# A change to a kernel

A Trainium2 kernel in Tile for eight cores. Each change is traced through the code before it is run; then its result is given, and at the end why.

## The inputs

From the reference program:

~~~python
D_MODEL = 1024
BATCH = 1
SEQ = 1024
DEPTH = 2
CTX_LEN = 256
GRID_W = 64
ROPE_BASE = 10000.0
Q_BLOCK = 128
RMS_EPS = 1e-6
LN_EPS = 1e-5
A_WIDTH = 512
A_KERNEL = 31
B_HEADS = 4
B_HEAD_DIM = 64
B_V_DIM = 2 * B_HEAD_DIM
B_QK_COLS = B_HEADS * 2 * B_HEAD_DIM
B_WIDTH = B_HEADS * B_V_DIM
AB_IN = 2 * A_WIDTH + 2 * B_QK_COLS + B_WIDTH
AB_OUT = A_WIDTH + B_WIDTH
C_HEADS = 16
C_NOPE = 64
C_ROPE = 32
C_V = 64
C_Q_RANK = 768
C_KV_RANK = 256
C_IN = C_Q_RANK + C_KV_RANK + C_ROPE
FFN_HIDDEN = 2816
FFN_KERNEL = 3
N_EVEN = (DEPTH + 1) // 2
N_ODD = DEPTH // 2
kernel_name = 'hybrid_conv_diffattn_mla_dit_trunk'
_drawn_inputs = setup_float32
def setup_float32(seed: int = 0) -> dict:
    key = jax.random.key(0)
    ks = iter(jax.random.split(key, 40))
    def nrm(shape, scale):
        return jax.random.normal(next(ks), shape, jnp.float32) * scale
    def gain(shape):
        return 1.0 + nrm(shape, 0.05)
    D = D_MODEL
    F = FFN_HIDDEN
    return {
        'x': nrm((BATCH, SEQ, D), 1.0),
        'c': nrm((BATCH, D), 1.0),
        'ctx': nrm((BATCH, CTX_LEN, D), 1.0),
        'c_ctx': nrm((D,), 1.0),
        'ada_w': nrm((DEPTH, D, 6 * D), 0.5 * D ** -0.5),
        'ada_b': nrm((DEPTH, 6 * D), 0.02),
        'norm_mix_pre': gain((DEPTH, D)),
        'norm_mix_post': gain((DEPTH, D)),
        'norm_ffn_pre': gain((DEPTH, D)),
        'norm_ffn_post': gain((DEPTH, D)),
        'ffn_w_up': nrm((DEPTH, D, 2 * F), D ** -0.5),
        'ffn_conv_w': nrm((DEPTH, FFN_KERNEL, F), FFN_KERNEL ** -0.5),
        'ffn_conv_b': nrm((DEPTH, F), 0.02),
        'ffn_w_down': nrm((DEPTH, F, D), F ** -0.5),
        'ab_w_in': nrm((N_EVEN, D, AB_IN), D ** -0.5),
        'a_conv_w': nrm((N_EVEN, A_KERNEL, A_WIDTH), A_KERNEL ** -0.5),
        'a_conv_b': nrm((N_EVEN, A_WIDTH), 0.02),
        'a_ln_g': gain((N_EVEN, A_WIDTH)),
        'a_ln_b': nrm((N_EVEN, A_WIDTH), 0.02),
        'b_lambda': nrm((N_EVEN, 4, B_HEAD_DIM), 0.1),
        'b_subln': gain((N_EVEN, B_V_DIM)),
        'ab_w_out': nrm((N_EVEN, AB_OUT, D), AB_OUT ** -0.5),
        'c_w_in': nrm((N_ODD, D, C_IN), D ** -0.5),
        'c_q_norm': gain((N_ODD, C_Q_RANK)),
        'c_kv_norm': gain((N_ODD, C_KV_RANK)),
        'c_w_uq': nrm((N_ODD, C_Q_RANK, C_HEADS * (C_NOPE + C_ROPE)), C_Q_RANK ** -0.5),
        'c_w_ukv': nrm((N_ODD, C_KV_RANK, C_HEADS * (C_NOPE + C_V)), C_KV_RANK ** -0.5),
        'c_w_out': nrm((N_ODD, C_HEADS * C_V, D), (C_HEADS * C_V) ** -0.5),
    }
def setup_float32(seed=0):
    import zlib
    import numpy as np
    out = dict(_drawn_inputs(seed))
    spreads = {}
    factors = {'norm_mix_pre': 3.671,
     'norm_ffn_post': 2.856,
     'ffn_conv_b': 7.992,
     'a_conv_b': 7.653,
     'a_ln_g': 5.226,
     'a_ln_b': 8.0,
     'b_lambda': 7.274,
     'b_subln': 3.791,
     'c_q_norm': 8.0,
     'c_kv_norm': 3.805}
    for name, (base, spread) in spreads.items():
        noise = np.random.default_rng([zlib.crc32(name.encode()), seed]).standard_normal(out[name].shape)
        drawn = base * np.exp(spread * noise) if base else spread * noise
        out[name] = jnp.asarray(drawn.astype(out[name].dtype))
    for name, factor in factors.items():
        out[name] = (out[name] * factor).astype(out[name].dtype)
    return out
def setup_inputs():
    return {k: jnp.asarray(v).astype(jnp.bfloat16) for k, v in setup_float32(0).items()}
~~~

## The kernel

This version passes the check below. Parts that the changes do not touch are left out, as marked.

~~~python
import numpy as np
import concourse.bass as bass
import concourse.tile as tile
# ... lines 4 to 9 stand in the diff
P = 128
GROUPS = [list(range(8))]
RMS_EPS = 1e-6
LN_EPS = 1e-5
LAMBDA_INIT = 0.2
def input_shard_spec():
    return {"ada_w": (None, None, ("core_a", "core_b", "hbm"))}
def rope_tables(dim, pos_rows, pos_cols):
    half = dim // 4
    inv = 10000.0 ** (-np.arange(half, dtype=np.float64) / half)
    ar = inv[:, None] * pos_rows[None, :]
    ac = inv[:, None] * pos_cols[None, :]
    ang = np.concatenate([ar, ar, ac, ac], axis=0)
    return np.cos(ang).astype(np.float32), np.sin(ang).astype(np.float32)
def rot_matrix(dim):
    half = dim // 4
    m = np.zeros((dim, dim), np.float32)
# ... lines 27 to 43 left out
    r0[64:, 64:] = rot_matrix(64)
    r1 = np.zeros((128, 32), np.float32)
    r1[64:96] = rot_matrix(32)
    cst = nc.inline_tensor(np.concatenate([np.eye(128, dtype=np.float32), r0, r1], 1), name="csts")
    em = np.ones((8, 2), np.float32)
    em[0, 0] = 0.0
    em[7, 1] = 0.0
    emt = nc.inline_tensor(em, name="edge_mask")
    from contextlib import ExitStack
    with ExitStack() as es:
        body(tc, nc, ins, out, pid, tab0, tab1, cst, emt, es)
def body(tc, nc, ins, out, pid, tab0, tab1, cst, emt, es):
    cp = es.enter_context(tc.sbuf_pool(name="cp", bufs=1))
    wp = es.enter_context(tc.sbuf_pool(name="wp", bufs=7))
    pp = es.enter_context(tc.psum_pool(name="pp", bufs=2))
    uid = [0]
    def nm(s):
# ... lines 61 to 71 stand in the diff
    def act(o, i, f, **k):
        nc.scalar.activation(o, i, f, **k)
    def coll(outt, send, pattern, key):
        with tc.collective(replica_groups=GROUPS, shared_outs=[outt], sems=1) as cc:
            (recv,) = cc.sems
            kw = {key: pattern}
            inc = cc.remote_dma_broadcast_einops(outt, send, remote_sem=recv, **kw)
            cc.wait_inc(recv, 16, acquire=[outt])
    cstf = cp.tile([P, 288], F32, name="cstf")
# ... lines 81 to 90 stand in the diff
    onesf = cp.tile([P, 128], F32, name="onesf")
    nc.vector.memset(onesf[:], 1.0)
    crow = cp.tile([16, 128], BF, name="crow")
    nc.scalar.dma_start(out=crow[0:8, :], in_=ins["c"][0, :].rearrange("(a b) -> a b", b=128))
    nc.scalar.dma_start(out=crow[8:16, :], in_=ins["c_ctx"][:].rearrange("(a b) -> a b", b=128))
    NV = 768
    ada_slots = []
    for l in range(2):
        pair = []
        for h in range(2):
            w = wslot()
            v = w[:, 0:4 * NV].rearrange("p (k n) -> p k n", n=NV)
            pair.append((w, v))
        ada_slots.append(pair)
    def load_ada(l):
        src = ins["ada_w"][l].rearrange("(h k p) n -> h p k n", p=128, h=2)
        for h in range(2):
            nc.sync.dma_start(out=ada_slots[l][h][1], in_=src[h])
    load_ada(0)
    vrow = cp.tile([P, 4, 128], BF, name="vrow")
    nc.vector.memset(vrow[:], 0.0)
    lrow = cp.tile([16, 64], BF, name="lrow")
# ... lines 113 to 123 left out
    vload("qn", 1, 77, ins["c_q_norm"][0].rearrange("(a b) -> a b", b=128), 6)
# ... lines 125 to 130 left out
    VOFF["acw"] = 128 + 86
# ... lines 132 to 135 left out
    edge = cp.tile([P, 2], F32, name="edge")
    nc.gpsimd.dma_start(out=edge[:], in_=emt[bass.ds(pid, 1), :].to_broadcast([P, 2]))
    pb_cm = tc.sbuf_pool(name="pb", bufs=1)
    pb = pb_cm.__enter__()
    pa_cm = tc.sbuf_pool(name="pa", bufs=1)
    pa = pa_cm.__enter__()
    win = pa.tile([P, 8, 384], BF, name="win")
    wsrc = ins["ab_w_in"][0].rearrange("(k p) n -> p k n", p=128)
    xt_tiles = []
    for i in range(10):
        t = pa.tile([P, 1024], BF, tag="xt", bufs=4, name=nm("xt"))
        src = ins["ctx"][0, i * 128:(i + 1) * 128, :] if i < 2 else ins["x"][0, (i - 2) * 128:(i - 1) * 128, :]
        nc.sync.dma_start(out=t[:], in_=src)
        xt_tiles.append(t)
# ... lines 150 to 153 left out
    rope = pa.tile([P, 2, 1024], F32, name="rope")
    nc.sync.dma_start(out=rope[:], in_=tab0[:])
    C0 = 166
    xres = cp.tile([P, 8, C0], F32, name="xres")
    xa = pa.tile([P, 1024], BF, name="xa")
    xb = pa.tile([38, 1024], BF, name="xb")
# ... lines 160 to 165 left out
    cT = cp.tile([P, 2, 8], BF, name="cT")
    pt = ps_t(BF)
    nc.tensor.transpose(pt[:, 0:16], crow[:, :], ident[0:16, 0:16])
    csig = cp.tile([P, 16], F32, name="csig")
    act(csig[:], pt[:, 0:16], ACTF.Sigmoid)
    nc.vector.tensor_tensor(cT[:].rearrange("p a b -> p (a b)"), pt[:, 0:16], csig[:], op=ALU.mult)
    vT = cp.tile([P, 512], F32, name="vT")
    pt = ps_t(BF)
    for t in range(4):
        nc.tensor.transpose(pt[:, t * 128:(t + 1) * 128], vrow[:, t, :], ident)
    nc.vector.tensor_copy(vT[:], pt[:, 0:512])
    lT = cp.tile([64, 16], F32, name="lT")
    pt = ps_t(BF)
    nc.tensor.transpose(pt[0:64, 0:16], lrow[:, :], ident[0:16, 0:16])
    nc.vector.tensor_copy(lT[:], pt[0:64, 0:16])
    def vcol(key, i=0, n=1):
        o = VOFF[key] + i
        return vT[:, o:o + n]
    mods = []
    def do_ada(l):
        ps = ps_o()
        for j in range(6):
            for k in range(8):
                nc.tensor.matmul(ps[:, 2 * j:2 * j + 2], lhsT=ada_slots[l][k // 4][1][:, k % 4, j * 128:(j + 1) * 128],
                                 rhs=cT[:, :, k], start=(k == 0), stop=(k == 7))
        send = cp.tile([P, 12], F32, name=f"adas{l}")
        nc.vector.tensor_copy(send[:], ps[:, 0:12])
        raw = cp.tile([P, 8, 12], F32, name=f"adar{l}")
        coll(raw[:], send[:], "R p f -> S p R f", "repeat")
        mod = cp.tile([P, 48, 2], F32, name=f"mod{l}")
        nc.vector.tensor_tensor(mod[:], raw[:].rearrange("p r (j v) -> p (r j) v", v=2),
                                vcol("ada_b", l * 48, 48).unsqueeze(2).to_broadcast([P, 48, 2]), op=ALU.add)
        d = {"mod": mod}
        for nme, m, g, plus in (("s1", 1, "mix_pre", 1.0), ("g1", 2, "mix_post", 0.0), ("s2", 4, "ffn_pre", 1.0), ("g2", 5, "ffn_post", 0.0)):
            t = cp.tile([P, 8, 2], F32, name=f"{nme}_{l}")
            nc.vector.scalar_tensor_tensor(t[:], mod[:, m * 8:m * 8 + 8, :], plus, vcol(g, l * 8, 8).unsqueeze(2).to_broadcast([P, 8, 2]),
                                           op0=ALU.add, op1=ALU.mult)
            d[nme] = t
        d["b1"] = mod[:, 0:8, :]
        d["b2"] = mod[:, 24:32, :]
# ... lines 206 to 212 stand in the diff
    nc.vector.memset(mhalf[:], -0.5)
    for i in range(10):
        xt = xt_tiles[i]
        junk = pa.tile([P, 1024], BF, tag="junk", bufs=2, name=nm("junk"))
        if i % 2 == 0:
            act(junk[:], xt[:], ACTF.Square, accum_out=ssq[:, i:i + 1])
        else:
            nc.vector.scalar_tensor_tensor(junk[:], xt[:], 1.0, xt[:], op0=ALU.mult, op1=ALU.mult, accum_out=ssq[:, i:i + 1])
        nc.vector.tensor_scalar(rst[:, i:i + 1], ssq[:, i:i + 1], 1.0 / 1024, RMS_EPS, op0=ALU.mult, op1=ALU.add)
        nc.gpsimd.tensor_tensor(rst[:, i:i + 1], rst[:, i:i + 1], mhalf[:, 0:1], op=ALU.pow)
        xn = pa.tile([P, 1024], BF, tag="xn", bufs=2, name=nm("xn"))
        nc.vector.tensor_scalar(xn[:], xt[:], rst[:, i:i + 1], None, op0=ALU.mult)
        pt = ps_t(BF)
        for k in range(8):
            nc.tensor.transpose(pt[:, k * 128:(k + 1) * 128], xn[:, k * 128:(k + 1) * 128], ident)
        dst = hxT[:, :, i * 128:(i + 1) * 128]
        srcp = pt[:].rearrange("p (k t) -> p k t", t=128)
        if i % 2 == 0:
# ... lines 231 to 239 stand in the diff
    for k in range(8):
        nc.vector.tensor_scalar(wc[:, k, :], win[:, k, :], M0["s1"][:, k, 1:2], None, op0=ALU.mult)
    pbias = ps_o()
    for ci, cs in enumerate((0, 256)):
# ... lines 244 to 250 stand in the diff
        for k in range(8):
            nc.tensor.matmul(pvb[:, v * 128:(v + 1) * 128], lhsT=b1b[:, k, v:v + 1].to_broadcast([P, 128]), rhs=win[:, k, 128:256],
                             start=(k == 0), stop=(k == 7))
    nc.vector.tensor_copy(vbias[:].rearrange("p a b -> p (a b)"), pvb[:, 0:256])
    pt = ps_t(BF)
    for k in range(8):
        nc.tensor.transpose(pt[:, k * 128:(k + 1) * 128], xa[:, k * 128:(k + 1) * 128], ident)
    nc.vector.tensor_copy(xres[:, :, 2:130], pt[:].rearrange("p (k t) -> p k t", t=128))
    pt = ps_t(BF)
    for k in range(8):
        nc.tensor.transpose(pt[:, k * 38:(k + 1) * 38], xb[:, k * 128:(k + 1) * 128], ident[0:38, 0:38])
    pv = pt[:, 0:304].rearrange("p (k t) -> p k t", t=38)
# ... lines 263 to 269 stand in the diff
        for k in range(8):
            nc.tensor.matmul(ps[:, 0:n], lhsT=w[:, k, 256:384], rhs=hxT[:, k, c0:c0 + n], start=(k == 0), stop=(k == 7))
        sg = pa.tile([64, 512], F32, tag="sg", bufs=2, name=nm("sg"))
        act(sg[:, 0:n], ps[64:128, 0:n], ACTF.Sigmoid, bias=qab[64:128, 1, v:v + 1])
        def glu(dst, a, b):
            nc.vector.scalar_tensor_tensor(dst, ps[0:64, a:b], qab[0:64, 1, v:v + 1], sg[:, a:b], op0=ALU.add, op1=ALU.mult)
        if c0 == 0:
            glu(u[0:64, 557:557 + 143], 0, 143)
            glu(u[64:128, 542:542 + 143], 113, 256)
        elif c0 == 256:
            glu(u[0:64, 15:527], 0, 512)
            glu(u[64:128, 0:15], 497, 512)
# ... lines 282 to 300 stand in the diff
            tb = pa.tile([P, 512], F32, tag="tb", bufs=2, name=nm("tb"))
            rc = rope[:, 0, c0 - 256:c0 - 256 + 512]
            rs = rope[:, 1, c0 - 256:c0 - 256 + 512]
            nc.gpsimd.tensor_tensor(ta[:], raw[:], rc, op=ALU.mult)
# ... lines 305 to 311 stand in the diff
        ps = ps_o()
        for k in range(8):
            nc.tensor.matmul(ps[:, 0:128], lhsT=hxT[:, k, i * 128:(i + 1) * 128], rhs=w[:, k, 128:256], start=(k == 0), stop=(k == 7))
        nc.vector.tensor_tensor(va[:, i, 0:128], ps[:, 0:128], vbias[:, v, :], op=ALU.add)
# ... lines 316 to 326 stand in the diff
    def conv_x():
        ps = ps_mm()
        for t in range(31):
            nc.tensor.matmul(ps[:], lhsT=diag[:, t, :], rhs=u[:, t:t + 512], start=(t == 0), stop=(t == 30))
        for h in range(2):
            act(usend[:, 4 * h:4 * h + 4, 2:130], ps[64 * h:64 * h + 64, :].rearrange("p (a b) -> p a b", b=128),
                ACTF.Identity, bias=acb[64 * h:64 * h + 64])
    def conv_c():
        ps = ps_mm()
        for t in range(31):
            nc.tensor.matmul(ps[:, 0:128], lhsT=diag[:, t, :], rhs=u[:, 542 + t:542 + t + 128], start=(t == 0), stop=(t == 30))
        for h in range(2):
            act(usend[:, 4 * h:4 * h + 4, 133:165], ps[64 * h:64 * h + 64, 0:128].rearrange("p (a b) -> p a b", b=32),
                ACTF.Identity, bias=acb[64 * h:64 * h + 64])
    def halos(t):
        nc.gpsimd.tensor_copy(t[:, 1:8, 0:2], t[:, 0:7, 128:130])
# ... lines 343 to 404 stand in the diff
        for a in range(0, kts, per):
            m = min(per, kts - a)
            w = wslot()
            v = w[:, 0:m * n].rearrange("p (k n) -> p k n", n=n)
            nc.sync.dma_start(out=v, in_=src[:, a:a + m, :])
            tiles.append(v)
        return lambda k: tiles[k // per][:, k % per, :]
    def load_up(l):
        src = ins["ffn_w_up"][l].rearrange("(k p) n -> p k n", p=128)
        ch = {}
        for c in range(6):
            n = 512 if c < 5 else 256
            for s in range(2):
                w = wslot()
                v = w[:, 0:8 * n].rearrange("p (k n) -> p k n", n=n)
                nc.sync.dma_start(out=v, in_=src[:, :, s * 2816 + c * 512:s * 2816 + c * 512 + n])
# ... lines 421 to 428 left out
    def rstd_from(pool, ps, C, inv_n, eps):
        r = pool.tile([P, C], F32, tag="rstd", bufs=2, name=nm("rstd"))
        nc.vector.tensor_scalar(r[:], ps, inv_n, eps, op0=ALU.mult, op1=ALU.add)
        act(r[:], r[:], ACTF.Ln)
        act(r[:], r[:], ACTF.Exp, scale=-0.5)
        return r
    def post_norm(pool, C, segs_, mm_emit, g, resid):
        yg = pool.tile([P, 8, C], F32, tag="yg", name=nm("yg"))
        sq = pool.tile([P, 8, C], BF, tag="sq", bufs=2, name=nm("sq"))
        st = ps_t()
        for m in range(8):
            ps = mm_emit(m)
            act(sq[:, m, :], ps, ACTF.Square)
# ... lines 442 to 447 left out
            e.tensor_tensor(yg[:, a:b, :], yg[:, a:b, :], r[:].unsqueeze(1).to_broadcast([P, b - a, C]), op=ALU.mult)
            e.tensor_tensor(resid[:, a:b, :], resid[:, a:b, :], yg[:, a:b, :], op=ALU.add)
    def pre_norm(pool, C, segs_, s, b_, resid, h):
        sq = pool.tile([P, 8, C], BF, tag="sq", bufs=2, name=nm("sq"))
        st = ps_t()
        for a, b in ((0, 3), (3, 5), (5, 8)):
            act(sq[:, a:b, :], resid[:, a:b, :], ACTF.Square)
        for m in range(8):
            nc.tensor.matmul(st[:, 0:C], lhsT=ones[:], rhs=sq[:, m, :], start=(m == 0), stop=(m == 7))
        r = rstd_from(pool, st[:, 0:C], C, 1.0 / 1024, RMS_EPS)
        t = pool.tile([P, 8, C], F32, tag="yg", name=nm("pn"))
        for a, b, e in ((0, 3, nc.vector), (3, 5, nc.gpsimd), (5, 8, nc.vector)):
            e.tensor_tensor(t[:, a:b, :], resid[:, a:b, :], r[:].unsqueeze(1).to_broadcast([P, b - a, C]), op=ALU.mult)
            for k in range(a, b):
                for c, d, v in segs_:
                    nc.vector.tensor_scalar(h[:, k, c:d], t[:, k, c:d], s[:, k, v:v + 1], b_[:, k, v:v + 1], op0=ALU.mult, op1=ALU.add)
# ... lines 464 to 470 stand in the diff
            gt = ps[:, 256:256 + C]
            a = pool.tile([P, C - 2], F32, tag="cva", bufs=3, name=nm("cva"))
            act(a[:], gt[:, 1:C - 1], ACTF.Identity, scale=vcol(cw, 22 + j), bias=vcol("cb", cb + j))
            nc.vector.scalar_tensor_tensor(a[:], gt[:, 0:C - 2], vcol(cw, j), a[:], op0=ALU.mult, op1=ALU.add)
# ... lines 475 to 481 stand in the diff
    for r in range(8):
        nc.tensor.matmul(stm[0:64, 0:C0], lhsT=ones[0:64, 0:64], rhs=urecv[:, r, :], start=(r == 0), stop=(r == 7))
    for r in range(8):
        nc.tensor.matmul(stm[0:64, 256:256 + C0], lhsT=ones[0:64, 0:64], rhs=usq[:, r, :], start=(r == 0), stop=(r == 7))
    mu = pm.tile([64, C0], F32, name="mu")
    nc.vector.tensor_scalar(mu[:], stm[0:64, 0:C0], 1.0 / 512, None, op0=ALU.mult)
    var = pm.tile([64, C0], F32, name="var")
    nc.vector.tensor_tensor(var[:], mu[:], mu[:], op=ALU.mult)
    nc.vector.scalar_tensor_tensor(var[:], stm[0:64, 256:256 + C0], 1.0 / 512, var[:], op0=ALU.mult, op1=ALU.subtract)
    nc.vector.tensor_scalar(var[:], var[:], 0.0, LN_EPS, op0=ALU.max, op1=ALU.add)
    act(var[:], var[:], ACTF.Ln)
    act(var[:], var[:], ACTF.Exp, scale=-0.5)
    un = pm.tile([64, 8, C0], F32, name="un")
    nc.vector.tensor_tensor(un[:], urecv[:], mu[:].unsqueeze(1).to_broadcast([64, 8, C0]), op=ALU.subtract)
    nc.vector.tensor_tensor(un[:], un[:], var[:].unsqueeze(1).to_broadcast([64, 8, C0]), op=ALU.mult)
    for r in range(8):
        act(yaT[64 * (r % 2):64 * (r % 2) + 64, r // 2, :], un[:, r, :], ACTF.Silu, scale=lT[:, r:r + 1], bias=lT[:, 8 + r:9 + r])
    lamt = cp.tile([P, 4, 64], BF, name="lamt")
    nc.gpsimd.dma_start(out=lamt[:], in_=ins["b_lambda"][:, :, :].to_broadcast([P, 4, 64]))
    lamp = cp.tile([P, 2, 64], F32, name="lamp")
    nc.vector.tensor_tensor(lamp[:], lamt[:, 0:4:2, :], lamt[:, 1:4:2, :], op=ALU.mult)
    lams = cp.tile([P, 2], F32, name="lams")
    nc.vector.tensor_reduce(lams[:], lamp[:], axis=AX.X, op=ALU.add)
    act(lams[:], lams[:], ACTF.Exp)
    nlam = cp.tile([P, 1], F32, name="nlam")
    nc.vector.tensor_tensor(nlam[:], lams[:, 1:2], lams[:, 0:1], op=ALU.subtract)
    nc.vector.tensor_scalar(nlam[:], nlam[:], -LAMBDA_INIT, None, op0=ALU.add)
    sub8 = cp.tile([P, 1], F32, name="sub8")
    nc.vector.tensor_scalar(sub8[:], vcol("subln"), 1.0 - LAMBDA_INIT, None, op0=ALU.mult)
    yd = pm.tile([P, 4, C0], F32, name="yd")
    nc.vector.scalar_tensor_tensor(yd[:], orecv[:, 1:8:2, :], nlam[:], orecv[:, 0:8:2, :], op0=ALU.mult, op1=ALU.add)
    ydq = pm.tile([P, 4, C0], BF, name="ydq")
    act(ydq[:], yd[:], ACTF.Square)
    rs = pm.tile([P, 4, C0], F32, name="rs")
    for hh in range(2):
        st = ps_t()
        nc.tensor.matmul(st[:, 0:2 * C0], lhsT=ones[:], rhs=ydq[:, 2 * hh:2 * hh + 2, :].rearrange("p a b -> p (a b)"), start=True, stop=True)
# ... lines 519 to 525 stand in the diff
        ps = ps_o()
        for k in range(8):
            rhs = yaT[:, k, :] if k < 4 else ybT[:, k - 4, :]
            nc.tensor.matmul(ps[:, 0:C0], lhsT=wo0(k)[:, m * 128:(m + 1) * 128], rhs=rhs, start=(k == 0), stop=(k == 7))
        return ps[:, 0:C0]
# ... lines 531 to 537 stand in the diff
        nc.vector.tensor_scalar(t[:, :, e1[0]:e1[1]], t[:, :, e1[0]:e1[1]], edge[:, 1:2], None, op0=ALU.mult)
    mask(h0, (0, 2), (130, 132))
    mask(h0, (132, 133), (165, 166))
    pm_cm.__exit__(None, None, None)
    pb_cm.__exit__(None, None, None)
    p2_cm = tc.sbuf_pool(name="p2", bufs=1)
    p2 = p2_cm.__enter__()
    G0 = C0 - 2
    hid0 = p2.tile([P, 22, G0], BF, name="hid0")
    ffn_up(p2, 0, C0, h0, hid0, up0)
    dn0 = load_down(0)
    def mm_dn0(m):
        ps = ps_o()
        for k in range(22):
            nc.tensor.matmul(ps[:, 0:G0], lhsT=dn0(k)[:, m * 128:(m + 1) * 128], rhs=hid0[:, k, :], start=(k == 0), stop=(k == 21))
        return ps[:, 0:G0]
# ... lines 554 to 560 stand in the diff
    wq = load_rows(ins["c_w_uq"][0].rearrange("(k p) n -> p k n", p=128), 6, 1536, 2)
    wkv = p2.tile([P, 2, 2, 128], BF, name="wkv")
    kvsrc = ins["c_w_ukv"][0].rearrange("(k p) n -> p k n", p=128)
    for h in range(2):
        for c in range(2):
            nc.sync.dma_start(out=wkv[:, :, c, h * 64:(h + 1) * 64], in_=kvsrc[:, :, bass.ds(pid * 256 + (h * 128 + c * 64), 64)])
    wo1 = load_rows(ins["c_w_out"][0].rearrange("(k p) n -> p k n", p=128), 8, 1024, 4)
    rp1 = p2.tile([P, 2, 128], F32, name="rp1")
    nc.sync.dma_start(out=rp1[64:96, :, :], in_=tab1[bass.ds(pid, 1), :, :, :].rearrange("a p c t -> (a p) c t"))
    cosb, sinb = rp1[64:96, 0, :], rp1[64:96, 1, :]
    latp = p2.tile([P, 2, 160], F32, name="latp")
    latq = p2.tile([P, 2, 160], BF, name="latq")
    for j in range(2):
        ps = ps_mm()
        for k in range(8):
            nc.tensor.matmul(ps[:, 0:G0], lhsT=ci_w(k)[:, 768 + j * 128:768 + (j + 1) * 128], rhs=h1[:, k, :], start=(k == 0), stop=(k == 7))
        nc.vector.tensor_copy(latp[:, j, 0:128], ps[:, XS])
        nc.vector.tensor_copy(latp[:, j, 128:160], ps[:, CS])
    act(latq[:], latp[:], ACTF.Square)
    st = ps_t()
# ... lines 581 to 594 stand in the diff
    nc.vector.tensor_copy(kps[64:96, 128:160], ps[64:96, CS])
    nc.vector.tensor_copy(kraw[64:96, :], ps[64:96, XS])
    pr = ps_mm()
    nc.tensor.matmul(pr[64:96, 0:128], lhsT=rot1, rhs=kraw[64:96, :], start=True, stop=True)
    kta = p2.tile([P, 128], F32, name="kta")
    ktb = p2.tile([P, 128], F32, name="ktb")
# ... lines 601 to 607 stand in the diff
    cqp = p2.tile([P, 6, 128], F32, name="cqp")
    cqq = p2.tile([P, 6, 128], BF, name="cqq")
    st = ps_t()
    for j in range(6):
        ps = ps_mm()
        for k in range(8):
            nc.tensor.matmul(ps[:, 0:128], lhsT=ci_w(k)[:, j * 128:(j + 1) * 128], rhs=h1[:, k, XS], start=(k == 0), stop=(k == 7))
        nc.vector.tensor_copy(cqp[:, j, :], ps[:, 0:128])
        act(cqq[:, j, :], ps[:, 0:128], ACTF.Square)
# ... lines 617 to 626 stand in the diff
            hd = 4 * g + hh
            for k in range(6):
                nc.tensor.matmul(ps[0:96, hh * 128:(hh + 1) * 128], lhsT=wq(k)[:, hd * 96:(hd + 1) * 96], rhs=cq[:, k, :], start=(k == 0), stop=(k == 5))
# ... lines 630 to 636 stand in the diff
        qa = p2.tile([P, 4, 128], F32, tag="qa", bufs=2, name=nm("qa"))
        qb = p2.tile([P, 4, 128], F32, tag="qb", bufs=2, name=nm("qb"))
# ... lines 639 to 645 stand in the diff
    for c0, r0, rn in ((0, 0, 3), (480, 3, 3), (960, 6, 2)):
        ps = ps_mm()
        n = rn * 160
        for j in range(2):
            wk = wkv[:, j, 0, :]
# ... lines 651 to 659 stand in the diff
        for j in range(2):
# ... lines 661 to 694 stand in the diff
        ps = ps_o()
        for k in range(8):
            nc.tensor.matmul(ps[:, 0:C1], lhsT=wo1(k)[:, m * 128:(m + 1) * 128], rhs=o1[:, k, :], start=(k == 0), stop=(k == 7))
        return ps[:, 0:C1]
    x1 = xres[:, :, 1:131]
# ... lines 700 to 706 stand in the diff
    p3 = es.enter_context(tc.sbuf_pool(name="p3", bufs=1))
    xtok = p3.tile([P, 1024], F32, name="xtok")
    grow = p3.tile([P, 1024], F32, name="grow")
    hid1 = p3.tile([P, 22, 128], BF, name="hid1")
    ffn_up(p3, 1, C1, h2, hid1, up1)
    dn1 = load_down(1)
    for q in range(2):
        pt = ps_t()
        for k in range(4):
            nc.tensor.transpose(pt[:, k * 128:(k + 1) * 128], xres[:, 4 * q + k, 2:130], identf)
        nc.vector.tensor_copy(xtok[:, q * 512:(q + 1) * 512], pt[:])
        pt = ps_t()
        for k in range(4):
            dg = p3.tile([P, 128], F32, tag="dg", bufs=2, name=nm("dg"))
            nc.vector.tensor_scalar(dg[:], identf, M1["g2"][:, 4 * q + k, 0:1], None, op0=ALU.mult)
            nc.tensor.matmul(pt[:, k * 128:(k + 1) * 128], lhsT=onesf[:], rhs=dg[:], start=True, stop=True)
        nc.vector.tensor_copy(grow[:, q * 512:(q + 1) * 512], pt[:])
    act(dum[0:1, 1:2], onesf[0:1, 0:1], ACTF.Ln)
    ys = []
    fs = p3.tile([P, 2], F32, name="fs")
    for q in range(2):
        ps = ps_o()
        for k in range(22):
            nc.tensor.matmul(ps[:], lhsT=hid1[:, k, :], rhs=dn1(k)[:, q * 512:(q + 1) * 512], start=(k == 0), stop=(k == 21))
        junk = p3.tile([P, 512], BF, tag="fj", bufs=2, name=nm("fj"))
        act(junk[:], ps[:], ACTF.Square, accum_out=fs[:, q:q + 1])
        ys.append(ps)
# ... lines 734 to 736 left out
    act(fr[:], fr[:], ACTF.Ln)
    act(fr[:], fr[:], ACTF.Exp, scale=-0.5)
    fin = p3.tile([P, 1024], BF, name="fin")
    for q in range(2):
        sl = slice(q * 512, (q + 1) * 512)
        t = p3.tile([P, 512], F32, tag="ft", bufs=2, name=nm("ft"))
# ... lines 743 to 747 left out
~~~

## The check

Each version is built for the chip and then run in the instruction-level simulator with its race detector on. The run must end, and the outputs must be finite and agree with the reference within bounds. A version can fail by a data race, a semaphore race, a deadlock, NaN or inf, wrong values, a read of memory that it has not written, or a refusal by the build. The simulator fills memory that was never written with NaN and refuses most reads of bytes that still belong to an earlier tile. Tile gives a tile its slot at its first write; tiles of one tag take their slots in the order in which the code first writes them, while other ready work may be reordered; a deadlock over slots is found when the kernel is built.

## Change 1, to the kernel above

~~~diff
--- before.py
+++ after.py
@@ -4,6 +4,7 @@
 from concourse import mybir
 BF = mybir.dt.bfloat16
 F32 = mybir.dt.float32
+HF = mybir.dt.float16
 ACTF = mybir.ActivationFunctionType
 ALU = mybir.AluOpType
 AX = mybir.AxisListType
@@ -61,11 +62,13 @@
         uid[0] += 1
         return f"{s}_{uid[0]}"
     def ps_mm():
-        return pp.tile([P, 512], F32, tag="mm", bufs=4, name=nm("mm"))
+        return pp.tile([P, 512], F32, tag="mm", bufs=3, name=nm("mm"))
+    def ps_mx():
+        return pp.tile([P, 512], F32, tag="mx", bufs=2, name=nm("mx"))
     def ps_o():
         return pp.tile([P, 512], F32, tag="o", bufs=2, name=nm("o"))
     def ps_t(dt=F32):
-        return pp.tile([P, 512] if dt == F32 else [P, 1024], dt, tag="t", bufs=2, name=nm("t"))
+        return pp.tile([P, 512] if dt == F32 else [P, 1024], dt, tag="t", bufs=1, name=nm("t"))
     WS = 4224
     def wslot():
         return wp.tile([P, WS], BF, tag="w", name=nm("w"))
@@ -81,10 +84,13 @@
     nc.scalar.dma_start(out=cstf[:], in_=cst[:])
     cstb = cp.tile([P, 288], BF, name="cstb")
     nc.vector.tensor_copy(cstb[:], cstf[:])
+    cst16 = cp.tile([P, 288], HF, name="cst16")
+    nc.vector.tensor_copy(cst16[:], cstf[:])
     ident = cstb[:, 0:128]
+    ident16 = cst16[:, 0:128]
     identf = cstf[:, 0:128]
-    rot0 = cstb[:, 128:256]
-    rot1 = cstb[64:96, 256:288]
+    rot0 = cst16[:, 128:256]
+    rot1 = cst16[64:96, 256:288]
     ones = cp.tile([P, 128], BF, name="ones")
     nc.vector.memset(ones[:], 1.0)
     dum = cp.tile([1, 2], F32, name="dum")
@@ -206,7 +212,7 @@
         mods.append(d)
     do_ada(0)
     M0 = mods[0]
-    hxT = pa.tile([P, 8, 1280], BF, name="hxT")
+    hxT = pa.tile([P, 8, 1280], HF, name="hxT")
     ssq = pa.tile([P, 10], F32, name="ssq")
     rst = pa.tile([P, 10], F32, name="rst")
     mhalf = cp.tile([P, 10], F32, name="mhalf")
@@ -231,9 +237,9 @@
             nc.vector.tensor_copy(dst, srcp)
         else:
             act(dst, srcp, ACTF.Copy)
-    wx = pa.tile([P, 8, 384], BF, name="wx")
-    wc = pa.tile([P, 8, 384], BF, name="wc")
-    b1b = pa.tile([P, 8, 2], BF, name="b1b")
+    wx = pa.tile([P, 8, 384], HF, name="wx")
+    wc = pa.tile([P, 8, 384], HF, name="wc")
+    b1b = pa.tile([P, 8, 2], HF, name="b1b")
     nc.vector.tensor_copy(b1b[:], M0["b1"])
     for k in range(8):
         nc.vector.tensor_scalar(wx[:, k, :], win[:, k, :], M0["s1"][:, k, 0:1], None, op0=ALU.mult)
@@ -244,7 +250,11 @@
         for k in range(8):
             nc.tensor.matmul(pbias[:, ci * 2:ci * 2 + 2], lhsT=win[:, k, cs:cs + 128], rhs=b1b[:, k, :], start=(k == 0), stop=(k == 7))
     qab = pb.tile([P, 2, 2], F32, name="qab")
-    nc.vector.tensor_copy(qab[:].rearrange("p a b -> p (a b)"), pbias[:, 0:4])
+    qsc = pb.tile([P, 1], F32, name="qsc")
+    nc.vector.memset(qsc[0:64], 0.125)
+    nc.vector.memset(qsc[64:128], 1.0)
+    nc.vector.tensor_scalar(qab[:, 0, :], pbias[:, 0:2], qsc[:], None, op0=ALU.mult)
+    nc.vector.tensor_copy(qab[:, 1, :], pbias[:, 2:4])
     vbias = pa.tile([P, 2, 128], F32, name="vbias")
     pvb = ps_o()
     for v in range(2):
@@ -263,7 +273,7 @@
     nc.vector.tensor_copy(xres[:, :, 0:2], pv[:, :, 0:2])
     nc.vector.tensor_copy(xres[:, :, 130:166], pv[:, :, 2:38])
     segs = [(0, 256, wc, 1), (256, 512, wx, 0), (768, 512, wx, 0)]
-    u = pb.tile([P, 700], BF, name="u")
+    u = pb.tile([P, 700], HF, name="u")
     nc.gpsimd.memset(u[:], 0.0)
     for c0, n, w, v in segs:
         ps = ps_mm()
@@ -282,19 +292,19 @@
         else:
             glu(u[64:128, 15:527], 0, 512)
             glu(u[0:64, 527:542], 0, 15)
-    qT = pb.tile([65, 1280], BF, name="qT")
-    kT = pb.tile([65, 1280], BF, name="kT")
+    qT = pb.tile([65, 1280], HF, name="qT")
+    kT = pb.tile([65, 1280], HF, name="kT")
     nc.gpsimd.memset(kT[64:65, :], 1.0)
     for c0, n, w, v in segs:
         ps = ps_mm()
         for k in range(8):
             nc.tensor.matmul(ps[:, 0:n], lhsT=w[:, k, 0:128], rhs=hxT[:, k, c0:c0 + n], start=(k == 0), stop=(k == 7))
         if v == 1:
-            act(qT[0:64, c0:c0 + n], ps[0:64, 0:n], ACTF.Identity, bias=qab[0:64, 0, v:v + 1])
+            act(qT[0:64, c0:c0 + n], ps[0:64, 0:n], ACTF.Identity, scale=0.125, bias=qab[0:64, 0, v:v + 1])
             act(kT[0:64, c0:c0 + n], ps[64:128, 0:n], ACTF.Identity, bias=qab[64:128, 0, v:v + 1])
         else:
-            raw = pa.tile([P, 512], BF, tag="raw", bufs=2, name=nm("raw"))
-            act(raw[:], ps[:], ACTF.Identity, bias=qab[:, 0, v:v + 1])
+            raw = pa.tile([P, 512], HF, tag="raw", bufs=2, name=nm("raw"))
+            act(raw[:], ps[:], ACTF.Identity, scale=qsc[:], bias=qab[:, 0, v:v + 1])
             pr = ps_mm()
             nc.tensor.matmul(pr[:], lhsT=rot0, rhs=raw[:], start=True, stop=True)
             ta = pa.tile([P, 512], F32, tag="ta", bufs=2, name=nm("ta"))
@@ -305,7 +315,7 @@
             nc.vector.tensor_tensor(tb[:], pr[:], rs, op=ALU.mult)
             nc.vector.tensor_tensor(qT[0:64, c0:c0 + n], ta[0:64, :], tb[0:64, :], op=ALU.add)
             nc.vector.tensor_tensor(kT[0:64, c0:c0 + n], ta[64:128, :], tb[64:128, :], op=ALU.add)
-    va = pb.tile([P, 10, 129], BF, name="va")
+    va = pb.tile([P, 10, 129], HF, name="va")
     nc.gpsimd.memset(va[:, :, 128:129], 1.0)
     for i in range(10):
         w, v = (wc, 1) if i < 2 else (wx, 0)
@@ -316,11 +326,11 @@
     pa_cm.__exit__(None, None, None)
     pm_cm = tc.sbuf_pool(name="pm", bufs=1, reuse_waits="tile")
     pm = pm_cm.__enter__()
-    diag = pb.tile([P, 31, 128], BF, name="diag")
+    diag = pb.tile([P, 31, 128], HF, name="diag")
     for t in range(31):
-        nc.gpsimd.tensor_scalar(diag[:, t, :], ident, vcol("acw", t), 1.0, op0=ALU.mult, op1=ALU.mult)
-    usend = pb.tile([64, 8, C0], BF, name="usend")
-    osend = pb.tile([P, 8, C0], BF, name="osend")
+        nc.gpsimd.tensor_scalar(diag[:, t, :], ident16, vcol("acw", t), 1.0, op0=ALU.mult, op1=ALU.mult)
+    usend = pb.tile([64, 8, C0], HF, name="usend")
+    osend = pb.tile([P, 8, C0], HF, name="osend")
     nc.gpsimd.memset(usend[:], 0.0)
     nc.gpsimd.memset(osend[:], 0.0)
     acb = vcol("acb")
@@ -343,62 +353,79 @@
         nc.gpsimd.tensor_copy(t[:, 0:7, 130:132], t[:, 1:8, 2:4])
         nc.gpsimd.tensor_copy(t[:, 1:8, 132:133], t[:, 0:7, 164:165])
         nc.gpsimd.tensor_copy(t[:, 0:7, 165:166], t[:, 1:8, 133:134])
-    def row_max_block(pool, qsl, ksl, krows, qt_n, chunks, qcol0, dst_row):
-        pmx = pool.tile([P, 4, 3], F32, tag="pm", bufs=2, name=nm("pm"))
-        nmx = pool.tile([P, 4], BF, tag="nmx", bufs=2, name=nm("nmx"))
+    def interleave(*gens):
+        gens = [g for g in gens if g is not None]
+        while gens:
+            for g in list(gens):
+                if next(g, 1) == 1:
+                    gens.remove(g)
+    def g_rowmax(pool, qsl, ksl, krows, qt_n, chunks, qcol0, dst_row):
+        nch = len(chunks)
         for qi in range(qt_n):
+            pmx = pool.tile([P, 3], F32, tag="pm", bufs=4, name=nm("pm"))
+            nmx = pool.tile([P, 1], HF, tag="nmx", bufs=4, name=nm("nmx"))
             for ci, (k0, kn) in enumerate(chunks):
-                ps = ps_mm()
+                ps = ps_mx()
                 nc.tensor.matmul(ps[:, 0:kn], lhsT=qsl[0:krows, qcol0 + qi * 128:qcol0 + (qi + 1) * 128],
                                  rhs=ksl[0:krows, k0:k0 + kn], start=True, stop=True)
-                nc.vector.reduce_max(pmx[:, qi, ci:ci + 1], ps[:, 0:kn], axis=AX.X)
-        nch = len(chunks)
-        nc.vector.tensor_reduce(nmx[:, 0:qt_n], pmx[:, 0:qt_n, 0:nch], axis=AX.X, op=ALU.max, negate=True)
-        pr = ps_t()
-        rp = 96 if krows == 96 else 64
-        for qi in range(qt_n):
-            nc.tensor.matmul(pr[rp:rp + 1, qi * 128:(qi + 1) * 128], lhsT=nmx[:, qi:qi + 1], rhs=ident, start=True, stop=True)
+                nc.vector.reduce_max(pmx[:, ci:ci + 1], ps[:, 0:kn], axis=AX.X)
+                yield 0
+            nc.vector.tensor_reduce(nmx[:], pmx[:, 0:nch], axis=AX.X, op=ALU.max, negate=True)
+            if qi == 0:
+                pr = ps_t()
+            rp = 96 if krows == 96 else 64
+            nc.tensor.matmul(pr[rp:rp + 1, qi * 128:(qi + 1) * 128], lhsT=nmx[:], rhs=ident16, start=True, stop=True)
         nc.vector.tensor_copy(dst_row, pr[rp:rp + 1, 0:qt_n * 128])
-    def blk0(qcol0, qt_n, kts):
+        yield 0
+    CH = [(0, 512), (512, 512), (1024, 256)]
+    def g_exp0(eT, qcol0, qt_n, kts):
         nq = qt_n * 128
-        chunks = [(0, 512), (512, 512), (1024, 256)] if kts == 10 else [(0, 256)]
-        row_max_block(pb, qT, kT, 64, qt_n, chunks, qcol0, qT[64:65, qcol0:qcol0 + nq])
-        eT = pb.tile([P, 10, 512], BF, tag="eT", bufs=2, name=nm("eT"))
         for kt in range(kts):
             ps = ps_mm()
             nc.tensor.matmul(ps[:, 0:nq], lhsT=kT[:, kt * 128:(kt + 1) * 128], rhs=qT[:, qcol0:qcol0 + nq], start=True, stop=True)
-            act(eT[:, kt, 0:nq], ps[:, 0:nq], ACTF.Exp, scale=0.125)
-        return eT
-    def pv0(eT, qcol0, qt_n, kts):
+            act(eT[:, kt, 0:nq], ps[:, 0:nq], ACTF.Exp)
+            yield 0
+    def rm0(qcol0, qt_n, kts):
+        return g_rowmax(pb, qT, kT, 64, qt_n, CH if kts == 10 else [(0, 256)], qcol0, qT[64:65, qcol0:qcol0 + qt_n * 128])
+    def g_pv0(eT, qcol0, qt_n, kts):
         for qi in range(qt_n):
             po = ps_o()
             for kt in range(kts):
                 nc.tensor.matmul(po[:, 0:129], lhsT=eT[:, kt, qi * 128:(qi + 1) * 128], rhs=va[:, kt, :], start=(kt == 0), stop=(kt == kts - 1))
+                if kt % 4 == 3:
+                    yield 0
             rz = pb.tile([P, 1], F32, tag="rz", bufs=3, name=nm("rz"))
             nc.vector.reciprocal(rz[:], po[:, 128:129])
-            on = pb.tile([P, 128], BF, tag="on", bufs=3, name=nm("on"))
+            on = pb.tile([P, 128], HF, tag="on", bufs=3, name=nm("on"))
             nc.vector.tensor_scalar(on[:], po[:, 0:128], rz[:], None, op0=ALU.mult)
-            pt = ps_t(BF)
-            nc.tensor.transpose(pt[:, 0:128], on[:], ident)
+            yield 0
+            pt = ps_o()
+            nc.tensor.matmul(pt[:, 0:128], lhsT=on[:], rhs=ident16, start=True, stop=True)
             tt = qcol0 // 128 + qi
             if tt < 2:
                 nc.vector.tensor_copy(osend[:, 4 * tt:4 * tt + 4, 133:165], pt[:, 0:128].rearrange("p (a b) -> p a b", b=32))
             else:
                 nc.vector.tensor_copy(osend[:, tt - 2, 2:130], pt[:, 0:128])
+            yield 0
+    def g_conv():
+        conv_c()
+        yield 0
+        conv_x()
+        halos(usend)
+        yield 0
     act(dum[0:1, 1:2], onesf[0:1, 0:1], ACTF.Ln)
-    e1 = blk0(256, 4, 10)
-    conv_c()
-    conv_x()
-    halos(usend)
-    urecv = pb.tile([64, 8, C0], BF, name="urecv")
+    eTs = [pb.tile([P, 10, 512], HF, tag="eT", bufs=2, name=nm("eT")) for _ in range(2)]
+    eTc = pb.tile([P, 2, 256], HF, name="eTc")
+    interleave(rm0(256, 4, 10))
+    interleave(g_exp0(eTs[0], 256, 4, 10), rm0(768, 4, 10))
+    interleave(g_conv())
+    urecv = pb.tile([64, 8, C0], HF, name="urecv")
     coll(urecv[:], usend[:], "R p S f -> S p R f", "rearrange")
-    e2 = blk0(768, 4, 10)
-    pv0(e1, 256, 4, 10)
-    e3 = blk0(0, 2, 2)
-    pv0(e2, 768, 4, 10)
-    pv0(e3, 0, 2, 2)
+    interleave(g_exp0(eTs[1], 768, 4, 10), rm0(0, 2, 2), g_pv0(eTs[0], 256, 4, 10))
+    interleave(g_exp0(eTc, 0, 2, 2), g_pv0(eTs[1], 768, 4, 10))
+    interleave(g_pv0(eTc, 0, 2, 2))
     halos(osend)
-    orecv = pb.tile([P, 8, C0], BF, name="orecv")
+    orecv = pb.tile([P, 8, C0], HF, name="orecv")
     coll(orecv[:], osend[:], "R p S f -> S p R f", "rearrange")
     def load_rows(src, kts, n, per):
         tiles = []
@@ -464,7 +491,7 @@
     def ffn_up(pool, l, C, h, g_out, up):
         cw, cb = f"cw{l}", l * 22
         for j in range(22):
-            ps = ps_mm()
+            ps = ps_mm() if j % 5 in (0, 2, 4) else ps_mx()
             for s in (1, 0):
                 for k in range(8):
                     nc.tensor.matmul(ps[:, s * 256:s * 256 + C], lhsT=up(s, j, k), rhs=h[:, k, :], start=(k == 0), stop=(k == 7))
@@ -475,7 +502,7 @@
             nc.vector.scalar_tensor_tensor(a[:], gt[:, 2:C], vcol(cw, 44 + j), a[:], op0=ALU.mult, op1=ALU.add)
             act(a[:], a[:], ACTF.Silu)
             nc.vector.tensor_tensor(g_out[:, j, :], ps[:, 1:C - 1], a[:], op=ALU.mult)
-    yaT = pm.tile([P, 4, C0], BF, name="yaT")
+    yaT = pm.tile([P, 4, C0], HF, name="yaT")
     usq = pm.tile([64, 8, C0], BF, name="usq")
     act(usq[:], urecv[:], ACTF.Square)
     stm = ps_t()
@@ -519,7 +546,7 @@
         nc.vector.tensor_scalar(rs[:, 2 * hh:2 * hh + 2, :].rearrange("p a b -> p (a b)"), st[:, 0:2 * C0], 1.0 / 128, RMS_EPS, op0=ALU.mult, op1=ALU.add)
     act(rs[:], rs[:], ACTF.Ln)
     act(rs[:], rs[:], ACTF.Exp, scale=-0.5)
-    ybT = pm.tile([P, 4, C0], BF, name="ybT")
+    ybT = pm.tile([P, 4, C0], HF, name="ybT")
     nc.vector.scalar_tensor_tensor(ybT[:], yd[:], sub8[:], rs[:], op0=ALU.mult, op1=ALU.mult)
     SEG0 = [(0, 132, 0), (132, 166, 1)]
     def mm_out0(m):
@@ -531,7 +558,7 @@
     fp_cm = None
     post_norm(pm, C0, SEG0, mm_out0, M0["g1"], xres)
     up0 = load_up(0)
-    h0 = cp.tile([P, 8, C0], BF, name="h0")
+    h0 = cp.tile([P, 8, C0], HF, name="h0")
     pre_norm(pm, C0, SEG0, M0["s2"], M0["b2"], xres, h0)
     def mask(t, e0, e1):
         nc.vector.tensor_scalar(t[:, :, e0[0]:e0[1]], t[:, :, e0[0]:e0[1]], edge[:, 0:1], None, op0=ALU.mult)
@@ -554,7 +581,7 @@
     SEGG = [(0, 132, 0), (132, 164, 1)]
     act(dum[0:1, 1:2], onesf[0:1, 0:1], ACTF.Ln)
     post_norm(p2, G0, SEGG, mm_dn0, M0["g2"], xres[:, :, 1:165])
-    h1 = p2.tile([P, 8, G0], BF, name="h1")
+    h1 = p2.tile([P, 8, G0], HF, name="h1")
     pre_norm(p2, G0, SEGG, M1["s1"], M1["b1"], xres[:, :, 1:165], h1)
     XS, CS = slice(1, 129), slice(132, 164)
     ci_w = load_rows(ins["c_w_in"][0].rearrange("(k p) n -> p k n", p=128), 8, 1056, 4)
@@ -581,14 +608,14 @@
     for j in range(2):
         nc.tensor.matmul(st[:, 0:160], lhsT=ones[:], rhs=latq[:, j, :], start=(j == 0), stop=(j == 1))
     rk = rstd_from(p2, st[:, 0:160], 160, 1.0 / 256, RMS_EPS)
-    lats = p2.tile([P, 2, 160], BF, name="lats")
+    lats = p2.tile([P, 2, 160], HF, name="lats")
     for j in range(2):
         nc.vector.scalar_tensor_tensor(lats[:, j, :], latp[:, j, :], vcol("kvn", j), rk[:], op0=ALU.mult, op1=ALU.mult)
-    lat = p2.tile([P, 8, 320], BF, name="lat")
+    lat = p2.tile([P, 8, 320], HF, name="lat")
     coll(lat[:], lats[:].rearrange("p j t -> p (j t)"), "R p f -> S p R f", "repeat")
     latv = lat[:].rearrange("p r (j t) -> p j r t", j=2)
-    kps = p2.tile([P, 160], BF, name="kps")
-    kraw = p2.tile([P, 128], BF, name="kraw")
+    kps = p2.tile([P, 160], HF, name="kps")
+    kraw = p2.tile([P, 128], HF, name="kraw")
     ps = ps_mm()
     for k in range(8):
         nc.tensor.matmul(ps[64:96, 0:G0], lhsT=ci_w(k)[:, 1024:1056], rhs=h1[:, k, :], start=(k == 0), stop=(k == 7))
@@ -601,7 +628,7 @@
     nc.vector.tensor_tensor(kta[64:96, :], ps[64:96, XS], cosb, op=ALU.mult)
     nc.vector.tensor_tensor(ktb[64:96, :], pr[64:96, 0:128], sinb, op=ALU.mult)
     nc.vector.tensor_tensor(kps[64:96, 0:128], kta[64:96, :], ktb[64:96, :], op=ALU.add)
-    kk = [p2.tile([P, 1280], BF, name=f"kk{i}") for i in range(2)]
+    kk = [p2.tile([P, 1280], HF, name=f"kk{i}") for i in range(2)]
     kpe_dst = kk[0][64:96, :].rearrange("p (r t) -> p r t", r=8)
     coll(kpe_dst, kps[64:96, :], "R p f -> S p R f", "repeat")
     nc.vector.tensor_copy(kk[1][64:96, :], kk[0][64:96, :])
@@ -617,10 +644,12 @@
     for j in range(6):
         nc.tensor.matmul(st[:, 0:128], lhsT=ones[:], rhs=cqq[:, j, :], start=(j == 0), stop=(j == 5))
     rq = rstd_from(p2, st[:, 0:128], 128, 1.0 / 768, RMS_EPS)
-    cq = p2.tile([P, 6, 128], BF, name="cq")
+    cq = p2.tile([P, 6, 128], HF, name="cq")
+    qn8 = p2.tile([P, 6], F32, name="qn8")
+    nc.vector.tensor_scalar(qn8[:], vcol("qn", 0, 6), 0.125, None, op0=ALU.mult)
     for j in range(6):
-        nc.vector.scalar_tensor_tensor(cq[:, j, :], cqp[:, j, :], vcol("qn", j), rq[:], op0=ALU.mult, op1=ALU.mult)
-    qsend = p2.tile([96, 8, 2, 128], BF, name="qsend")
+        nc.vector.scalar_tensor_tensor(cq[:, j, :], cqp[:, j, :], qn8[:, j:j + 1], rq[:], op0=ALU.mult, op1=ALU.mult)
+    qsend = p2.tile([96, 8, 2, 128], HF, name="qsend")
     for g in range(4):
         ps = ps_mm()
         for hh in range(4):
@@ -630,7 +659,7 @@
         psv = ps[:].rearrange("p (h t) -> p h t", t=128)
         qv = qsend[:, 2 * g:2 * g + 2, :, :].rearrange("p s h t -> p (s h) t")
         act(qv[0:64], psv[0:64], ACTF.Copy)
-        qraw = p2.tile([P, 4, 128], BF, tag="qraw", bufs=2, name=nm("qraw"))
+        qraw = p2.tile([P, 4, 128], HF, tag="qraw", bufs=2, name=nm("qraw"))
         act(qraw[64:96], psv[64:96], ACTF.Copy)
         pr = ps_mm()
         nc.tensor.matmul(pr[64:96, :], lhsT=rot1, rhs=qraw[64:96].rearrange("p h t -> p (h t)"), start=True, stop=True)
@@ -639,7 +668,7 @@
         nc.vector.tensor_tensor(qa[64:96], psv[64:96], cosb.unsqueeze(1).to_broadcast([32, 4, 128]), op=ALU.mult)
         nc.vector.tensor_tensor(qb[64:96], pr[64:96, :].rearrange("p (h t) -> p h t", t=128), sinb.unsqueeze(1).to_broadcast([32, 4, 128]), op=ALU.mult)
         nc.vector.tensor_tensor(qv[64:96], qa[64:96], qb[64:96], op=ALU.add)
-    qq = p2.tile([P, 2, 1024], BF, name="qq")
+    qq = p2.tile([P, 2, 1024], HF, name="qq")
     coll(qq[0:96].rearrange("p h (r t) -> p h r t", t=128), qsend[:], "R p S h t -> S p h R t", "rearrange")
     for i in range(2):
         nc.gpsimd.memset(kk[i][96:97, :], 1.0)
@@ -651,9 +680,9 @@
             nc.tensor.matmul(ps[:, 0:n], lhsT=wk, rhs=latv[:, j, r0:r0 + rn, :], start=(j == 0), stop=(j == 1))
         act(kk[0][0:64, c0:c0 + n], ps[0:64, 0:n], ACTF.Copy)
         nc.vector.tensor_copy(kk[1][0:64, c0:c0 + n], ps[64:128, 0:n])
-    v1 = p2.tile([P, 10, 2, 65], BF, name="v1")
+    v1 = p2.tile([P, 10, 2, 65], HF, name="v1")
     nc.gpsimd.memset(v1[:, :, :, 64:65], 1.0)
-    latf = p2.tile([P, 2, 1280], BF, name="latf")
+    latf = p2.tile([P, 2, 1280], HF, name="latf")
     nc.gpsimd.tensor_copy(latf[:].rearrange("p j (r t) -> p j r t", r=8), latv)
     for kt in range(10):
         ps = ps_o()
@@ -661,34 +690,51 @@
             wv = wkv[:, j, 1, :]
             nc.tensor.matmul(ps[:, 0:128], lhsT=latf[:, j, kt * 128:(kt + 1) * 128], rhs=wv, start=(j == 0), stop=(j == 1))
         nc.vector.tensor_copy(v1[:, kt, :, 0:64], ps[:, 0:128].rearrange("p (h c) -> p h c", c=64))
-    SC1 = 96.0 ** -0.5
-    o1send = p2.tile([P, 8, 130], BF, name="o1send")
+    SC1 = 8.0 * 96.0 ** -0.5
+    o1send = p2.tile([P, 8, 130], HF, name="o1send")
     nc.gpsimd.memset(o1send[:, 0:1, 0:1], 0.0)
     nc.gpsimd.memset(o1send[:, 7:8, 129:130], 0.0)
-    on1 = p2.tile([P, 8, 128], BF, name="on1")
-    for i, b in ((0, 0), (1, 0), (0, 1), (1, 1)):
-        qT1 = qq[:, i, :]
-        row_max_block(p2, qT1, kk[i], 96, 4, [(0, 512), (512, 512), (1024, 256)], b * 512, qq[96:97, i, b * 512:(b + 1) * 512])
-        eT = p2.tile([P, 10, 512], BF, tag="eT1", bufs=2, name=nm("eT1"))
+    on1 = p2.tile([P, 8, 128], HF, name="on1")
+    def rm1(i, b):
+        return g_rowmax(p2, qq[:, i, :], kk[i], 96, 4, CH, b * 512, qq[96:97, i, b * 512:(b + 1) * 512])
+    def g_exp1(eT, i, b):
         for kt in range(10):
             ps = ps_mm()
             nc.tensor.matmul(ps[:], lhsT=kk[i][0:97, kt * 128:(kt + 1) * 128], rhs=qq[0:97, i, b * 512:(b + 1) * 512], start=True, stop=True)
             act(eT[:, kt, :], ps[:], ACTF.Exp, scale=SC1)
+            yield 0
+    def g_pv1(eT, i, b):
         for qi in range(4):
             po = ps_o()
             for kt in range(10):
                 nc.tensor.matmul(po[:, 0:65], lhsT=eT[:, kt, qi * 128:(qi + 1) * 128], rhs=v1[:, kt, i, :], start=(kt == 0), stop=(kt == 9))
+                if kt % 4 == 3:
+                    yield 0
             rz = p2.tile([P, 1], F32, tag="rz1", bufs=3, name=nm("rz1"))
             nc.vector.reciprocal(rz[:], po[:, 64:65])
             t = b * 4 + qi
             nc.vector.tensor_scalar(on1[:, t, i * 64:(i + 1) * 64], po[:, 0:64], rz[:], None, op0=ALU.mult)
+            yield 0
             if i == 1:
-                pt = ps_t(BF)
-                nc.tensor.transpose(pt[:, 0:128], on1[:, t, :], ident)
+                pt = ps_o()
+                nc.tensor.matmul(pt[:, 0:128], lhsT=on1[:, t, :], rhs=ident16, start=True, stop=True)
                 nc.vector.tensor_copy(o1send[:, t, 1:129], pt[:, 0:128])
+                yield 0
+    blocks = [(0, 0), (1, 0), (0, 1), (1, 1)]
+    eTq = {}
+    for step in range(6):
+        gens = []
+        if 1 <= step <= 4:
+            eTq[step - 1] = p2.tile([P, 10, 512], HF, tag="eT1", bufs=2, name=nm("eT1"))
+            gens.append(g_exp1(eTq[step - 1], *blocks[step - 1]))
+        if step <= 3:
+            gens.append(rm1(*blocks[step]))
+        if step >= 2:
+            gens.append(g_pv1(eTq[step - 2], *blocks[step - 2]))
+        interleave(*gens)
     nc.gpsimd.tensor_copy(o1send[:, 1:8, 0:1], o1send[:, 0:7, 128:129])
     nc.gpsimd.tensor_copy(o1send[:, 0:7, 129:130], o1send[:, 1:8, 1:2])
-    o1 = p2.tile([P, 8, 130], BF, name="o1")
+    o1 = p2.tile([P, 8, 130], HF, name="o1")
     coll(o1[:], o1send[:], "R p S f -> S p R f", "rearrange")
     C1 = 130
     def mm_out1(m):
@@ -700,7 +746,7 @@
     SEG1 = [(0, C1, 0)]
     post_norm(p2, C1, SEG1, mm_out1, M1["g1"], x1)
     up1 = load_up(1)
-    h2 = cp.tile([P, 8, C1], BF, name="h2")
+    h2 = cp.tile([P, 8, C1], HF, name="h2")
     pre_norm(p2, C1, SEG1, M1["s2"], M1["b2"], x1, h2)
     mask(h2, (0, 1), (129, 130))
     p2_cm.__exit__(None, None, None)
~~~

### Trace

1. Hunks in order.
 - `HF` is added.
 - PSUM tags become mm 3, mx 2 (new), o 2, t 1.
 - `cst16` and `ident16` are added in cp; `rot0` and `rot1` become fp16 views.
 - `hxT`, `wx`, `wc`, `b1b`, `u`, `qT`, `kT`, `raw`, `va`, `diag`, `usend`, `osend` become fp16.
 - `qsc` is added, and `qab` is written in two halves.
 - `row_max_block`, `blk0` and `pv0` become generators driven by `interleave`; `eTs` and `eTc` are added.
 - `ffn_up` alternates `ps_mm` and `ps_mx`.
 - `yaT`, `ybT`, `h0`, `h1`, `h2` and the layer-1 activations become fp16.
 - `qn8` scales q by 0.125, and `SC1` is multiplied by 8.
 - The layer-1 attention runs in six interleaved steps.

2. PSUM banks. Each tile is 128 x 2 KiB: F32 512 columns, or BF 1024 columns. Before: 4 + 2 + 2 = 8. After: 3 + 2 + 2 + 1 = 8. The Trainium skill's PSUM page gives 8 banks per partition, so the total fits exactly.

3. Are two `t` tiles ever live with `bufs=1`? In the startup phase every `pt` is copied out before the next is written. `stm` holds both statistics in one tile, at columns 0 and 256; the `st` in `for hh in range(2)` follows after `stm` is read. `post_norm` keeps `st` while `mm_emit` uses `ps_o`. In `g_rowmax`, `pr` stays open over four query tiles, but the interleaved partners use `ps_mm` and `ps_o`: both attention output transposes now read `pt = ps_o()`. No `interleave` call has two rowmax generators. The single slot does not close a cycle in the printed code.

4. The other tags.
 - mm: at most a `ps` and a `pr` together (rotary parts), against 3 slots.
 - mx: in rowmax each tile is read by `reduce_max` at once.
 - o: `g_pv0` writes po0, pt0, po1, pt1; po0 is free after `on`, pt0 after its copy. `pbias` and `pvb` take two slots, as does `ys`, with nothing of that tag after `ys` in the printed lines.
 - `ffn_up` has j = 0, 2, 4 on mm and 1, 3 on mx; j = 21 gives 1, so mx. Each `ps` ends with its own `tensor_tensor`. No cycle.

5. Interleave order, layer 0. `next(g, 1) == 1` is true only on exhaustion, because the generators yield 0. The first call finishes `rm0(256, 4, 10)`, which writes `qT[64:65, 256:768]`. The second runs exp on 256:768 while rowmax reads `qT[0:64, 768:1280]` and writes row 64 of that range: the columns are disjoint. The third runs exp at 768, whose row was completed, beside `rm0(0, 2, 2)` on 0:256 and pv of `eTs[0]`. The fourth exponentiates 0:256 and the last consumes `eTc`. Every row-64 byte is written before its read, and `kT[64:65]` is memset to 1.0.

6. Buffers of exp. `eTs` takes both slots of tag eT once; all 10 x 512 columns are written before pv. `eTc` is `[P, 2, 256]`, written for kt 0 and 1 with nq = 256. pv of `eTs[0]` reads `eT[:, kt, qi*128...]`, filled one call earlier. No unwritten read.

7. Layer 1. Step 0: rowmax of block 0. Step 1: exp 0, rowmax 1. Step 2: exp 1, rowmax 2, pv 0. Step 3: exp 2 needs the slot of `eTq[0]`, whose pv ended in step 2. Step 5: pv 3 only. Blocks are (0,0), (1,0), (0,1), (1,1), so at i = 1 both halves of `on1[:, t, :]` exist: (0,0) ran pv in step 2 and (1,0) in step 3. Row 96 of `qq` is written by rowmax of the same block one step before exp reads `qq[0:97]`; `kk[i][96:97]` is memset.

8. `pmx` and `nmx`. Each qi takes a new tile of 4 slots; ci writes columns 0..2 and the reduction reads `pmx[:, 0:nch]`, with nch = 3, or 1 for the context. `nmx` is consumed by the following matmul into `pr`. Four `start=True` matmuls write separate columns of `pr`'s bank and none accumulates, so clearing the bits harms nothing under the PSUM page's rule.

9. Scaling. Layer 0: `raw` has `scale=qsc[:]`, 0.125 on partitions 0:64 and 1 on 64:128, and `qab[:, 0, :]` carries the same factor on its bias. The rotation acts linearly within each half, so q is divided by 8 and k is not. The context path has `scale=0.125` with the scaled bias. Exp now has no scale. Layer 1: `qn8` scales both nope and rope parts of q, and `SC1 = 8 * 96^-0.5` undoes it. The max row is taken from the same scaled scores. The algebra agrees.

10. Does fp16 overflow? Gains are about 3.7 for the mixing norm, 8 for `c_q_norm` (now 1 after the factor 0.125) and 3.8 for `c_kv_norm`. A layer-0 score over 8 is near 13 in spread, with maxima around a hundred at most; 65504 is far away. The fp16 maximum is rounded by a few hundredths, and the same row shifts numerator and the ones-column sum. Exponentials lie near or below 1, and tiny ones only underflow. Mantissa precision rises from bf16.

11. Operand legality. Matmuls now mix BF weights with HF activations, for example `lhsT=win` with `rhs=b1b`, or `wo0(k)` with `yaT`. The Trainium skill does not say that both must be one 16-bit type; neither operand is fp32, which is the case needing separate weight loading. Were the fp16 tensors left with a true transpose into a BF tile? `on` and `on1` were the two, and both became matmuls against `ident16` into F32. `xn`, `xa`, `xb`, `crow`, `vrow`, `lrow` stay BF with BF `ident`. Collective pairs `lats`/`lat`, `kps`/`kk`, `qsend`/`qq`, `usend`/`urecv`, `osend`/`orecv`, `o1send`/`o1` match in dtype, and no plain DMA casts to HF.

12. SBUF, with cp, wp, pb and pa counted in full, rounded to 32 bytes.
 - wp: 7 x 8448 = 59136.
 - pa: 83104 (`hxT` 20480, `xt` 8192, `rope` 8192, `win`/`wx`/`wc` 18432, `ta`/`tb` 8192, `junk`/`xn` 8192, `sg` 4096, `xa`/`xb` 4096, `raw` 2048, `vbias` 1024, small 160).
 - pb: 50368 (eT 20480, `diag` 7936, four exchange buffers 10624, `u`, `qT`, `kT`, `va` 9120, `eTc` 1024, `on` 768, small 416).
 - cp: 20160 from the printed tiles.

 The sum is 212768. The SBUF page gives about 208 KiB. The printed tiles just fit, with next to nothing left; growth is about 1.7 KB (`cst16` 576, `eTc` 1024, the rest small). Tiles in omitted lines and the pools' exact accounting are not visible, so a refusal for space stays open but is not shown.

13. Weighing. Ordering, slots, scaling and dtypes close. The riskiest new access is exp reading row 64 or 96 while another rowmax runs; the disjoint column ranges of `qT[64:65, qcol0:qcol0 + qt_n * 128]` and the one-step lag in `for step in range(6)` close it. The remaining danger is the thin space margin of step 12. The forecast is a pass.

Verdict before the run: it passes the check (chance of passing: 76 in 100).

### Result

The version passed the check.

## Why change 1 passed

A near version read memory that it had not written, or went out of bounds:

~~~text
concourse.bass_interp.WorkerFailure: Worker process crashed during simulation: 1 (exit code 1), 2 (exit code 1), 3 (exit code 1), 4 (exit code 1), 5 (exit code 1), 6 (exit code 1), 7 (exit code 1), 8 (exit code 1)
Worker 1 raised RuntimeError: Attempt to read data for sbuf tensor eTc_765 (id: 94) accessed memory that's uninitialized
(The other workers' errors are in this exception's `raised`, and on stderr.)
~~~

From that version to this one:

~~~diff
--- before.py
+++ after.py
@@ -423,5 +423,6 @@
     coll(urecv[:], usend[:], "R p S f -> S p R f", "rearrange")
     interleave(g_exp0(eTs[1], 768, 4, 10), rm0(0, 2, 2), g_pv0(eTs[0], 256, 4, 10))
-    interleave(g_exp0(eTc, 0, 2, 2), g_pv0(eTs[1], 768, 4, 10), g_pv0(eTc, 0, 2, 2))
+    interleave(g_exp0(eTc, 0, 2, 2), g_pv0(eTs[1], 768, 4, 10))
+    interleave(g_pv0(eTc, 0, 2, 2))
     halos(osend)
     orecv = pb.tile([P, 8, C0], HF, name="orecv")
~~~

The easiest place to break was the context block. `g_exp0(eTc, 0, 2, 2)` traces one write per trip: `eTc[:, 0]`, then `yield 0`, then `eTc[:, 1]`. `g_pv0` yields inside its key loop only at `if kt % 4 == 3`, which kts = 2 never reaches, so its first turn traces reads of both `eTc[:, 0]` and `eTc[:, 1]`.

In the near version all three generators sat in one `interleave` call. Round one would trace the write of slice 0, four matmuls of `eTs[1]`, then the read of slice 1, whose write came only in round two. Dependencies follow the order in which the code traces accesses, so nothing could make that read wait for a later write. The near run's message names `eTc_765` as uninitialized; that slice 1 is the part read is derived from the code.

Here `interleave(g_exp0(eTc, 0, 2, 2), g_pv0(eTs[1], 768, 4, 10))` exhausts both generators before `interleave(g_pv0(eTc, 0, 2, 2))` begins, so both slices are written first. The other blocks keep the same separation: `eTs[0]` and `eTs[1]` are filled in earlier calls, and `eTq` lags one step. The rule comes from the code, confirmed by the message.

On a chip. No chip run of this version is shown, and a pass in the simulator leaves that open.

The trace in hindsight. Steps 5 and 6 decided it, by placing the `eTc` reads in the last call. They did not test the `kt % 4 == 3` yield, the reason a shared call fails, and step 13 named another access as riskiest.

Step 5, "The third runs exp at 768", is false: the third `interleave` call is `g_conv()`, and exp at 768 is in the fourth. "The fourth exponentiates 0:256" is false: that is the fifth. Step 6, "filled one call earlier", is false: `eTs[0]` is filled in the second call and read in the fourth, two calls later.

Step 11, "which is the case needing separate weight loading", is false: with fp32 operands the matmul call loads the weights itself; the verdict did not rest on that clause. Step 10 rested on estimated score sizes. Step 12's total, 212768 bytes, recounts correctly but excludes left-out lines. The pass settles, for the build and simulator, the open doubts on space, mixed 16-bit operands and fp16 range.

To carry over. When generators are interleaved round-robin, trace where the consumer first yields against how far the producer has written by then; a yield condition such as `kt % 4 == 3` may never fire for a short block, so all its producer's writes must be traced before the consumer's first turn, which finishing the producer in an earlier call ensures.
